# A change to a kernel

A Trainium2 kernel in raw Bass. Each change is traced through the code before it is run; then its result is given, and at the end why.

## The inputs

From the reference program:

~~~python
D_MODEL = 1024
BATCH = 1
SEQ = 256
DEPTH = 2
DEC_BATCH = 8
DEC_SEQ = 1
PAST_LEN = 2048
PAGE_SIZE = 128
N_A = DEPTH // 2
N_B = DEPTH - N_A
PLE_DIM = 256
CONV_W = 31
N_HEADS = 16
QK_NOPE = 64
QK_ROPE = 32
V_HEAD = 64
Q_LORA = 384
KV_LORA = 256
ROPE_THETA = 10000.0
SCALE = 1.0 / math.sqrt(QK_NOPE + QK_ROPE)
N_GROUPS = 4
EXPERTS_PER_GROUP = 8
N_EXPERTS = N_GROUPS * EXPERTS_PER_GROUP
TOP_K = 2
EXPERT_FF = 512
MOE_BLOCK = 128
Q_BLOCK = 128
EPS = 1e-6
kernel_name = 'yoco_conformer_mla_hmoe_step'
~~~

The reference program's inputs, by name, type and shape:

~~~text
x_prompt: float32 [1, 256, 1024]
x_sample: float32 [8, 1, 1024]
cache_conv: float32 [1, 8, 30, 1024]
cache_latent: float32 [160, 128, 256]
cache_kpe: float32 [160, 128, 32]
page_table: int32 [8, 16]
p_prompt: float32 [2, 1, 256, 256]
p_sample: float32 [2, 8, 1, 256]
g_mix: float32 [2, 1024]
g_ffn: float32 [2, 1024]
g_ple: float32 [2, 1024]
g_final: float32 [1024]
conv_w_in: float32 [1, 1024, 2048]
conv_b_in: float32 [1, 2048]
conv_w_dw: float32 [1, 31, 1024]
conv_b_dw: float32 [1, 1024]
conv_ln_g: float32 [1, 1024]
conv_ln_b: float32 [1, 1024]
conv_w_out: float32 [1, 1024, 1024]
conv_b_out: float32 [1, 1024]
g_kv_in: float32 [1024]
w_dkv: float32 [1024, 256]
g_kv_lat: float32 [256]
w_kr: float32 [1024, 32]
w_uk: float32 [256, 16, 64]
w_uv: float32 [256, 16, 64]
w_dq: float32 [1, 1024, 384]
g_q_lat: float32 [1, 384]
w_uq: float32 [1, 384, 1536]
w_o: float32 [1, 1024, 1024]
w_group: float32 [2, 1024, 4]
b_group: float32 [2, 4]
w_inner: float32 [2, 1024, 4, 8]
b_inner: float32 [2, 4, 8]
w_exp_gate: float32 [2, 32, 1024, 512]
w_exp_up: float32 [2, 32, 1024, 512]
w_exp_down: float32 [2, 32, 512, 1024]
w_ple_gate: float32 [2, 1024, 1024]
b_ple_gate: float32 [2, 1024]
w_ple_proj: float32 [2, 256, 1024]
~~~

## The kernel

This version passes the check below. Parts that the changes do not touch are left out, as marked.

~~~python
from contextlib import ExitStack
import concourse.bass as bass
from concourse import mybir
import numpy as np
F32 = mybir.dt.float32
BF16 = mybir.dt.bfloat16
I32 = mybir.dt.int32
U32 = mybir.dt.uint32
ALU = mybir.AluOpType
ACT = mybir.ActivationFunctionType
AX = mybir.AxisListType
P = 128
D = 1024
DC = D // P
SEQ = 256
NB = 8
T = SEQ + NB
TILES = [(0, P), (P, P), (SEQ, NB)]
PAST = 2048
PAGE = 128
PAGES = PAST // PAGE
CW = 31
CTX = CW - 1
H = 16
NOPE, ROPE, VH = 64, 32, 64
QL, KL = 384, 256
QC, KC = QL // P, KL // P
SCALE = float(1.0 / np.sqrt(NOPE + ROPE))
# ... lines 29 to 39 left out
PER = P // SLOT
# ... lines 41 to 47 left out
J = PAST // P
CACHE = J * (KL + ROPE)
UP = 2 * DC * FF
# ... lines 51 to 53 left out
SHIFT = SEQ + PER * (STEPS - 1)
# ... lines 55 to 67 left out
def constants():
    c = np.zeros((P, NCONST), np.float32)
    def put(name, rows, value):
        a, n = CONST[name]
        c[rows, a:a + n] = value
    i = np.arange(P)
    put("ident", slice(None), np.eye(P))
    put("before", slice(None), i[:, None] < i[None, :])
    diagonal = np.where(i[None, :] <= i[:, None], 0.0, NEG)
    put("mask", slice(None), np.concatenate([diagonal, np.zeros((P, P)), diagonal], axis=1))
    pos = np.concatenate([np.arange(SEQ), np.full(NB, PAST)]).astype(np.float32)
    half = ROPE // 2
# ... lines 80 to 82 left out
    both = np.concatenate([cos, cos, -sin, sin], axis=0)
    put("rope", slice(0, 64), both)
    put("rope", slice(64, 128), both)
    put("iota", slice(None), np.arange(WIDE)[None, :])
    put("steps", slice(None), SLOT * np.arange(1, 9)[None, :])
    put("valid", slice(None), np.stack([i < n for _, n in TILES], axis=1))
    put("heads", slice(None), (i[:, None] % 32) == np.arange(H)[None, :])
    put("own", slice(0, NB), (i[None, :] // H) == np.arange(NB)[:, None])
    put("sub", slice(None), (i % 8)[:, None])
    put("slot_of", slice(None), P * np.arange(E // PER)[None, :] + i[:, None])
    put("group_at", slice(None), WIDE * np.arange(GROUPS + 3)[None, :] - P)
    put("over_of", slice(None), SLOT * E + P * np.arange(MAX_OVER // PER)[None, :] + i[:, None])
    put("fold", slice(None), (i % SLOT)[:, None] == np.arange(SLOT)[None, :])
# ... lines 96 to 100 left out
        self.sem = ctx.enter_context(nc.semaphore(name))
        self.base = 0
    def at(self, n):
        return self.base + n
    def ended(self, n):
        self.base += n
def setup_state(nc, ctx):
    s = Names()
    def sb(name, shape, dt=F32):
        return ctx.enter_context(nc.sbuf_tensor(name, shape, dt))
    def sem(name, layer):
        return ctx.enter_context(nc.semaphore(f"{name}{layer}"))
# ... lines 113 to 116 left out
    s.uT = sb("uT", [P, DC, T])
# ... lines 118 to 125 left out
    s.ps = ctx.enter_context(nc.psum_tensor("ps", [P, 8, 512], F32))
# ... lines 127 to 134 left out
    s.sums = Count(ctx, nc, "sums")
# ... lines 136 to 183 left out
    s.second = Count(ctx, nc, "second")
# ... lines 185 to 207 left out
    for layer in range(2):
# ... lines 209 to 218 left out
        s.over_sems.append(ov)
# ... lines 220 to 223 left out
def col(s, name, rows=slice(None)):
    a, n = CONST[name]
    return s.const[rows, a:a + n]
# ... lines 227 to 234 left out
def turn(pe, s, g, pieces, banks=4):
    if g >= banks:
        sem = (s.turned_out_dve, s.turned_out_act)[g % 2]
        pe.wait_ge(sem.sem, (g - banks) // 2 + 1)
    for src, at in pieces:
# ... lines 240 to 242 left out
        last = pe.transpose(s.ps[0:m, 8 - banks + g % banks, at:at + n], src, col(s, "ident", slice(0, n))[:, 0:n])
    last.then_inc(s.turned.sem, 1)
def turned_copy(nc, engine, s, g, copies, banks=4, on_act=None):
    on_act = g % 2 == 1 if on_act is None else on_act
    engine.wait_ge(s.turned.sem, g + 1)
    bank = s.ps[:, 8 - banks + g % banks, :]
# ... lines 249 to 272 left out
def cols_of(m, n, at=0):
    return lambda bank: bank[0:m, at:at + n]
# ... lines 275 to 277 left out
def setup_stage(nc, s, io):
    with ExitStack() as ctx:
        rows = ctx.enter_context(nc.sbuf_tensor("vec_rows", [P, 2, P], F32))
# ... lines 281 to 284 left out
        for c in range(DC):
            groups.append(([(xin[0:n, i, c * P:(c + 1) * P], t0) for i, (t0, n) in enumerate(TILES)],
                           [(s.hT[:, c, :], cols_of(P, T))]))
        groups.append(([(rows[:, 0, :], 0), (rows[0:NVEC - P, 1, :], P)], [(s.vec[:], cols_of(P, NVEC))]))
        for half in range(2):
            groups.append(([(taps[:, (4 * half + c) * P:(4 * half + c + 1) * P], c * CW) for c in range(4)],
                           [(s.taps[:, 4 * half:4 * half + 4, :].rearrange("p c k -> p (c k)"),
                             cols_of(P, 4 * CW))]))
        with nc.Block() as block:
# ... lines 294 to 302 left out
            def _(act):
                def load(dst, src):
                    act.dma_start(dst, src).then_inc(s.small_in.sem, 16)
                load(rows[:, 0, :], io["vectors"][0:P])
                load(rows[0:NVEC - P, 1, :], io["vectors"][P:NVEC])
# ... lines 308 to 372 left out
    n.squares_on_act, n.squares_on_dve, n.sums, n.root_on_act, n.apply = \
# ... lines 374 to 377 left out
def conv_stage(nc, s, io, ctxT):
    with ExitStack() as ctx:
        def sb(name, shape):
            return ctx.enter_context(nc.sbuf_tensor(name, shape, F32))
# ... lines 382 to 398 left out
        odd = sb("odd", [P, 2, SEQ])
        moved = late[:, :].rearrange("p (q c k) -> p q c k", q=PER, c=DC)
        part = sb("sample_part", [P, DC, NB])
        norm = rms_norm(nc, s, s.hT, s.uT, VEC["g_mix"], sq)
# ... lines 403 to 406 left out
        for c in range(DC):
            groups.append(([(ctx_rows[:, i, c * P:(c + 1) * P], 120 * i) for i in range(2)],
                           [(ctxT[:, c, :], cols_of(P, NB * CTX))]))
        for i in range(2):
            for k in range(PLE // P):
                groups.append(([(pin[0:n, i, j, k * P:(k + 1) * P], t0) for j, (t0, n) in enumerate(TILES)],
                               [(s.pT[:, i, k, :], cols_of(P, T))]))
        s.groups += len(groups)
        with nc.Block() as block:
            @block.sync
            def _(sp):
# ... lines 418 to 423 left out
                for i in range(2):
                    early.append((pin[:, i, 0:2, :], io["p_prompt"][i, 0].rearrange("(i p) d -> p i d", p=P)))
                    early.append((pin[0:NB, i, 2, :], io["p_sample"][i].rearrange("b s d -> (b s) d")))
# ... lines 427 to 446 left out
            def _(pe):
                norm.sums(pe)
                for m in range(DC):
# ... lines 450 to 452 left out
                    for half in range(2):
                        a = half * D + m * P
                        for k in range(DC):
                            if m == 0 and half == 0:
                                pe.wait_ge(s.normed.sem, norm.ready(k))
                            last = pe.matmul(s.ps[:, 2 * (m % 2) + half, 0:T], w_in[:, k, a:a + P], s.uT[:, k, :],
# ... lines 459 to 466 left out
                for i in range(len(pe_chunks)):
# ... lines 468 to 471 left out
                    for j in range(STEPS):
                        for q in range(PER):
                            last = pe.matmul(s.ps[SLOT * q:SLOT * (q + 1), 4 + i, 0:SEQ], diag[:, i % 2, q, j, :],
                                             copies_of[:, i % 2, q, PER * j:PER * j + SEQ],
# ... lines 476 to 478 left out
            def _(act):
# ... lines 480 to 506 left out
                for i, c in enumerate(pe_chunks):
                    act.wait_ge(s.conv_tap.sem, s.conv_tap.at(i + 1))
                    b = VEC["b_dw"] + c
                    nc.scalar.activation(acc[:, c, 0:SEQ], s.ps[:, 4 + i, 0:SEQ], ACT.Identity, bias=s.vec[:, b:b + 1])
# ... lines 511 to 519 left out
            def _(dve):
# ... lines 521 to 547 left out
                for j, c in enumerate(dve_chunks):
                    dve.wait_ge(s.conv_z.sem, s.conv_z.at(c + 1))
                    b = VEC["b_dw"] + c
                    even = acc[:, c, 0:SEQ]
                    for k in range(CW):
                        w, out = s.taps[:, c, k:k + 1], (even, odd[:, j % 2, :])[k % 2]
                        if k == 0:
                            tap = V.tensor_scalar(out, z[:, c, 0:SEQ], w, s.vec[:, b:b + 1], ALU.mult, ALU.add)
                        elif k == 1:
                            if j >= 2:
                                dve.wait_ge(s.conv_acc.sem, s.conv_acc.at((j - 1) * (CW + 1)))
                            tap = V.tensor_scalar(out, z[:, c, k:k + SEQ], w, None, ALU.mult)
                        else:
                            dve.wait_ge(s.conv_acc.sem, s.conv_acc.at(n - 1))
                            tap = V.scalar_tensor_tensor(out=out, in0=z[:, c, k:k + SEQ], scalar=w, in1=out,
# ... lines 563 to 573 left out
                link(V.tensor_reduce(part[:], ctx4, AX.X, ALU.add))
# ... lines 575 to 583 left out
                new = acc[:, :, SEQ:T]
                link(V.tensor_tensor(new, z[:, :, CTX + SEQ:CTX + T],
                                     s.taps[:, :, CTX:CW].broadcast_to([P, DC, NB]), ALU.mult))
                link(V.tensor_tensor(new, new, part[:], ALU.add))
# ... lines 588 to 596 left out
        for half in range(2):
            four = range(4 * half, 4 * half + 4)
            groups.append(([(z[:, c, SEQ:SEQ + CTX], (c % 4) * P) for c in four],
                           [(tail[:, 512 * half:512 * half + 512], cols_of(CTX, 512))]))
            groups.append(([(z[:, c, CTX + SEQ:CTX + T], (c % 4) * P) for c in four],
                           [(last_rows[:, 512 * half:512 * half + 512], cols_of(NB, 512))]))
# ... lines 603 to 621 left out
        def silu(act):
# ... lines 623 to 627 left out
            for c in range(DC):
                act.wait_ge(s.gated.sem, s.gated.at(DC + c + 1))
                b = VEC["ln_b"] + c
                nc.scalar.activation(s.uT[:, c, :], acc[:, c, :], ACT.Silu, bias=s.vec[:, b:b + 1])\
# ... lines 632 to 647 left out
        project_residual(nc, s, w_out, s.uT, DC, bias=VEC["b_out"], before=mean_and_squares,
# ... lines 649 to 715 left out
def expert_up(pe, s, up, xT, bank, ready=None):
# ... lines 717 to 730 left out
def route_stage(nc, s, io, layer, m):
    with ExitStack() as ctx:
        def sb(name, shape, dt=F32):
            return ctx.enter_context(nc.sbuf_tensor(f"{name}{layer}", shape, dt))
        rows = m.u_rows
        later, owner = sb("later", [1, MAX_OVER, E]), sb("owner", [1, MAX_OVER])
        squares = rows[:, :, :].rearrange("p i d -> p (i d)")[:, 0:DC * T].rearrange("p (c t) -> p c t", c=DC)
# ... lines 738 to 760 left out
        b, blk, row = sb("b", [P, 2, 3]), sb("blk", [P, 2, 3]), m.row
        norm = rms_norm(nc, s, s.hT, s.uT, VEC["g_ffn"] + DC * layer, squares)
        g0 = s.groups
        groups = []
        for i, (t0, n) in enumerate(TILES):
            for half in range(2):
                dst = rows[0:n, i, :].rearrange("t (c p) -> t c p", c=DC)[:, :, 64 * half:64 * half + 64]
                groups.append(([(s.uT[:, c, t0:t0 + n], (c % 4) * P) for c in range(4 * half, 4 * half + 4)],
                               [(dst, lambda bank, n=n: bank[0:n, :].rearrange("t (p c) -> t c p", c=DC))]))
        def busy(pe, n):
            for k in range(n):
                pe.matmul(s.ps[:, 3, 0:T], s.ones[:], s.uT[:, k % DC, :], start=True, stop=True)
        with nc.Block() as block:
# ... lines 774 to 777 left out
            def _(pe):
                norm.sums(pe)
                for k in range(DC):
                    pe.wait_ge(s.normed.sem, norm.ready(k))
                    last = pe.matmul(s.ps[0:G + E, 2, 0:T], s.router[:, layer, k, :], s.uT[:, k, :],
# ... lines 783 to 786 left out
                for i, (t0, n) in enumerate(TILES):
                    last = pe.transpose(s.ps[0:n, 0, 64 * i:64 * i + G + E], logitsT[:, t0:t0 + n],
                                        col(s, "ident", slice(0, G + E))[:, 0:G + E])
# ... lines 790 to 829 left out
            def _(dve):
# ... lines 831 to 834 left out
                V.tensor_copy(counting[:, 1, :], col(s, "before"))
# ... lines 836 to 935 left out
                link(V.tensor_tensor(later[:], col(s, "iota", slice(0, 1))[:, 0:MAX_OVER]
# ... lines 937 to 949 left out
def select(nc, s, sel, rel, at, first=0):
# ... lines 951 to 953 left out
        last = nc.vector.tensor_scalar(sel[:, i, :], slots, rel[:, bass.ds(at + i, 1)], None, ALU.is_equal)
    yield last
    for i in range(3):
        last = nc.vector.scalar_tensor_tensor(out=sel[:, i, :], in0=slots, scalar=rel[:, bass.ds(at + 3 + i, 1)],
                                              in1=sel[:, i, :], op0=ALU.is_equal, op1=ALU.add)
    yield last
def weigh(nc, m, rows, parts, slot_of):
    for k in range(TOPK):
        last = nc.vector.scalar_tensor_tensor(out=parts[0:rows, k, :], in0=m.wide[0:rows, 1, k, :], scalar=slot_of,
                                              in1=m.wide[0:rows, 0, k, :], op0=ALU.is_equal, op1=ALU.mult)
    yield last
    yield nc.vector.tensor_tensor(parts[0:rows, 0, :], parts[0:rows, 0, :], parts[0:rows, 1, :], ALU.add)
# ... lines 966 to 969 left out
def dispatched(pe, s, m, f, bank, at=0):
    for c in (2 * f, 2 * f + 1):
        for t, (_, rows) in enumerate(TILES):
            last = pe.matmul(s.ps[:, bank, (c % 2) * WIDE + at:(c % 2 + 1) * WIDE], rows_of(m, t, c),
                             m.sel[0:rows, t, at:WIDE], start=(t == 0), stop=(t == 2))
    return last
def dispatch_copy(copy, s, xT, f, bank, at=0):
    return copy(xT[:, 2 * f:2 * f + 2, at:WIDE],
                s.ps[:, bank, :].rearrange("p (c t) -> p c t", c=2)[:, :, at:WIDE])
def first_inputs(s):
    return s.uT[:, :, :].rearrange("p c t -> p (c t)")[:, 0:DC * WIDE].rearrange("p (c t) -> p c t", c=DC)
def experts_stage(nc, s, io, layer, m):
    with ExitStack() as ctx:
        def sb(name, shape):
            return ctx.enter_context(nc.sbuf_tensor(f"{name}{layer}", shape, F32))
# ... lines 985 to 1011 left out
        def blocks_of(engine, n, block, quad_begins=None, quad_ends=None, after=None):
# ... lines 1013 to 1029 left out
        with nc.Block() as block:
# ... lines 1031 to 1074 left out
            def _(pe):
# ... lines 1076 to 1090 left out
                def widen(n):
# ... lines 1092 to 1094 left out
                    for k in range(TOPK):
                        for i, (t0, rows) in enumerate(TILES):
                            last = pe.matmul(s.ps[:, 6 + k, t0:t0 + rows], s.ones[0:rows, :], diag[0:rows, k, i, 0:rows],
# ... lines 1098 to 1177 left out
            def _(act):
# ... lines 1179 to 1181 left out
                def diagonal(source):
                    for k in range(TOPK):
                        for i, (_, rows) in enumerate(TILES):
                            last = nc.scalar.activation(diag[0:rows, k, i, 0:rows],
                                                        col(s, "ident", slice(0, rows))[:, 0:rows], ACT.Copy,
                                                        scale=source[0:rows, k, i:i + 1])
# ... lines 1188 to 1224 left out
                for c in range(DC):
                    act.wait_ge(s.added.sem, s.added.at(DC * (quads - 1) + c + 1))
                    gain = VEC["g_ple"] + DC * layer + c
                    nc.scalar.activation(s.uT[:, c, :], s.hT[:, c, :], ACT.Copy, scale=s.vec[:, gain:gain + 1])\
# ... lines 1229 to 1335 left out
def moe(nc, s, io, layer, on_sync=None):
    with ExitStack() as ctx:
        def sb(name, shape, dt=F32):
            return ctx.enter_context(nc.sbuf_tensor(f"{name}{layer}", shape, dt))
        m = Names()
        m.gates, m.row = sb("gates", [P, TOPK, 3]), sb("row", [P, TOPK, 3])
# ... lines 1342 to 1364 left out
def ple_stage(nc, s, io, layer, m, on_sync=None):
    last = layer == 1
    sums = 2 if last else 3
    v = ple_views(s)
    w, _ = ple_weights(s)
    with ExitStack() as ctx:
# ... lines 1371 to 1377 left out
        with nc.Block() as block:
# ... lines 1379 to 1381 left out
            def _(pe):
                def gate_products(c):
                    if c >= 2:
                        pe.wait_ge(s.scaled.sem, s.scaled.at(c - 1))
                    for k in range(DC):
                        mm = pe.matmul(s.ps[:, c % 2, 0:T], w[:, k, c * P:(c + 1) * P], s.uT[:, k, :],
# ... lines 1388 to 1392 left out
                def turn_rows(c):
# ... lines 1394 to 1398 left out
                    pe.transpose(s.ps[0:NB, 3, (c % 4) * P:(c % 4 + 1) * P], v.latent_in[:, c, SEQ:T],
# ... lines 1400 to 1425 left out
            def _(act):
# ... lines 1427 to 1441 left out
                if last:
# ... lines 1443 to 1450 left out
                    act.dma_start(io["out_y_prompt"][0, P:SEQ], y[:, 1, :]).then_inc(s.stores.sem, 16)
# ... lines 1452 to 1503 left out
def attention_weights(s):
    w = Names()
    at = [0]
    def part(slot, k, n):
        a = at[0]
        at[0] = a + k * n
        return up_room(s, slot)[:, a:a + k * n].rearrange("p (k n) -> p k n", k=k)
    w.kr = part(0, DC, 2 * ROPE)
    w.dkv = part(0, DC, KL)
    w.dq = part(0, DC, QL)
    w.uk = part(0, KC, H * NOPE)
    at[0] = 0
    w.uq = part(1, QC, H * P)
    w.uv = part(1, KC, H * VH)
    at[0] = 0
    w.o = part(PLE_SLOT, DC, D)
    return w
def load_attention(sp, s, io, w):
# ... lines 1522 to 1525 left out
    load(w.kr[:, :, 0:ROPE], io["w_kr"].rearrange("(k p) n -> p k n", p=P), 0)
    load(w.dq, io["w_dq"][0].rearrange("(k p) n -> p k n", p=P), 1)
    uq = w.uq.rearrange("p k (h n) -> p k h n", n=P)
    src = io["w_uq"][0].rearrange("(k p) (h n) -> p k h n", p=P, n=NOPE + ROPE)
    for k in range(QC):
        load(uq[:, k, :, 0:NOPE + ROPE], src[:, k], 2)
    load(w.uk, io["w_uk"].rearrange("(k p) h n -> p k (h n)", p=P), 3)
    load(w.uv, io["w_uv"].rearrange("(k p) h n -> p k (h n)", p=P), 3)
def dense(pe, s, bank, w, a, m, xT, kc, cols=slice(0, T), ready=None):
# ... lines 1535 to 1538 left out
        last = pe.matmul(s.ps[0:m, bank, 0:n], w[:, k, a:a + m], xT[:, k, cols], start=(k == 0), stop=(k == kc - 1))
# ... lines 1540 to 1586 left out
def mla_stage(nc, s, io):
    w = attention_weights(s)
    with ExitStack() as ctx:
        def sb(name, shape, stack=ctx, dt=F32):
            return stack.enter_context(nc.sbuf_tensor(name, shape, dt))
        cT = sb("cT", [P, KC, T])
        kpe = sb("kpeT", [ROPE, T])
        oT = sb("oT", [P, DC, T])
        c_new = sb("c_new", [NB, KL])
        qlat = sb("qlat", [P, KC, NB, 32])
        idx = sb("cache_rows", [P, NB], dt=I32)
        top, total = sb("s_max", [P, NB]), sb("s_sum", [P, NB])
        prompt = ExitStack()
        at = [0]
        def part(rows, *shape):
            a, n = at[0], int(np.prod(shape))
            at[0] = a + n
            names = "abc"[:len(shape)]
            split = f"p ({' '.join(names)}) -> p {' '.join(names)}"
            return s.w_ple[0:rows, :, :].rearrange("p k n -> p (k n)")[:, a:a + n]\
                .rearrange(split, **dict(zip(names[1:], shape[1:])))
        QT = part(NOPE + ROPE, H, T)
        KT = part(NOPE + ROPE, H, SEQ)
        qpe = part(ROPE, NB, 32)
        probs = part(P, 2, 3 * P), part(P, 2, 3 * P)
        q_pairs = part(P, H // 2, 2 * NB)
        a = CACHE + H * VH
        V = up_room(s, 0)[:, CACHE:a], up_room(s, 1)[:, CACHE:a]
        scores = up_room(s, 0)[:, UP - 3 * P:UP], up_room(s, 1)[:, a:a + 3 * P]
        rope = CONST["rope"][0]
        def roped(dst, bank, at, width=T, per_token=None):
            def result(V_, bank, link):
                cos = s.const[at:at + ROPE, rope:rope + T]
                sin = s.const[at + ROPE:at + 2 * ROPE, rope:rope + T]
                link(V_.tensor_tensor(tmp[at:at + ROPE, 0, :], bank[at:at + ROPE, 0:T], cos, ALU.mult))
                link(V_.tensor_tensor(tmp[at:at + ROPE, 1, :], bank[at + ROPE:at + 2 * ROPE, 0:T], sin, ALU.mult))
                add = V_.tensor_tensor(dst, tmp[at:at + ROPE, 0, :], tmp[at:at + ROPE, 1, :], ALU.add)
                if per_token is None:
                    return add
                link(add)
                return V_.tensor_tensor(dst, dst, per_token, ALU.mult)
            return result
        early = ExitStack()
        tmp = sb("rope_parts", [P, 2, T], early)
        raw = sb("latent_raw", [P, KC, T], early)
        raw_q = sb("query_latent_raw", [P, QC, T], early)
        rstd2 = sb("latent_rstd", [P, T], early)
# ... lines 1634 to 1642 left out
        half = ROPE // 2
# ... lines 1644 to 1650 left out
        def pool_part(pool):
# ... lines 1652 to 1654 left out
            G_.tensor_copy(w.kr[:, :, ROPE:ROPE + half], w.kr[:, :, half:ROPE])
            G_.tensor_copy(w.kr[:, :, ROPE + half:2 * ROPE], w.kr[:, :, 0:half]).then_inc(s.swapped.sem, 1)
# ... lines 1657 to 1659 left out
            G_.tensor_copy(idx[:], pagesf[:])
            G_.memset(qlat[:], 0.0)
            G_.memset(qpe[:], 0.0)
# ... lines 1663 to 1665 left out
            a = NOPE + ROPE
            G_.tensor_copy(uq[:, :, a:a + half], uq[:, :, NOPE + half:a])
            G_.tensor_copy(uq[:, :, a + half:a + ROPE], uq[:, :, NOPE:NOPE + half])
# ... lines 1669 to 1683 left out
        def rotary_key(pe, b):
            pe.wait_ge(s.swapped.sem, s.swapped.at(1))
            return dense(pe, s, b, w.kr, 0, 2 * ROPE, v.latent_in, DC)
# ... lines 1687 to 1693 left out
        chunked(nc, s, [("dve", invert),
                        ("pe", lambda pe: pe.wait_ge(s.attn_in[0].sem, s.attn_in[0].at(32))),
                        latent(0), latent(1), ("dve", raw_squares),
                        ("job", rotary_key, roped(kpe[:], None, 0, per_token=s.rstd[0:ROPE, :])),
# ... lines 1698 to 1703 left out
        def query(h):
            rot = roped(QT[NOPE:NOPE + ROPE, h, :], None, NOPE)
# ... lines 1706 to 1709 left out
        def keys(j):
            def result(V_, bank, link):
                V_.tensor_copy(KT[0:NOPE, 2 * j, :], bank[0:NOPE, 0:SEQ])
                return V_.tensor_copy(KT[0:NOPE, 2 * j + 1, :], bank[NOPE:P, 0:SEQ])
            return ("job", lambda pe, b: dense(pe, s, b, w.uk, j * P, P, cT, KC, slice(0, SEQ)), result)
        def values(i, half):
            def products(pe, b):
                for k in range(KC):
                    last = pe.matmul(s.ps[:, b, :], cT[:, k, i * P:(i + 1) * P],
                                     w.uv[:, k, 512 * half:512 * half + 512], start=(k == 0), stop=(k == KC - 1))
                return last
            return ("job", products,
                    lambda V_, bank, link: V_.tensor_copy(V[i][:, 512 * half:512 * half + 512], bank))
        query_norm = rms_norm(nc, s, raw_q, cq, VEC["g_q"], sb("query_squares", [P, QC, T], early), chunks=QC)
        def queries_act(act):
            query_norm.squares_on_act()
            query_norm.root_on_act(act)
            nc.scalar.copy(KT[NOPE:NOPE + ROPE, :, :],
                           kpe[:, 0:SEQ].rearrange("p (a t) -> p a t", a=1).broadcast_to([ROPE, H, SEQ]))
        chunked(nc, s, [("dve", lambda dve: query_norm.squares_on_dve()),
                        ("pe", lambda pe: pe.wait_ge(s.attn_in[3].sem, s.attn_in[3].at(32))),
                        keys(0), keys(1), ("pe", query_norm.sums), keys(2), keys(3), ("dve", query_norm.apply)]
                + [keys(j) for j in range(4, H // 2)] + [query(h) for h in range(H)]
                + [values(i, half) for i in range(2) for half in range(2)], on_act=queries_act,
                act_results={H // 2 + h: lambda bank, h=h: nc.scalar.copy(QT[0:NOPE, h, :], bank[0:NOPE, 0:T])
                             for h in range(H)})
        early.close()
# ... lines 1737 to 1742 stand in the diff
        for j in range(H // 2):
            groups.append(([(w.uk[:, k, j * P:(j + 1) * P], k * P) for k in range(KC)],
                           [(ukT[:, j, :], cols_of(P, KL))]))
        for i, (t0, n) in enumerate(TILES):
            groups.append(([(cT[:, c, t0:t0 + n], c * P) for c in range(KC)],
                           [(rows[0:n, i, :], cols_of(n, KL))]))
        for i, (t0, n) in enumerate(TILES):
            groups.append(([(kpe[:, t0:t0 + n], 0)], [(kpe_rows[0:n, i, :], cols_of(n, ROPE))]))
        g0 = s.groups
        def turned(g):
            return (g + 1) // 2, g // 2
        with nc.Block() as block:
            @block.sync
            def _(sp):
                on_dve, on_act = turned(g0 + len(groups))
                sp.wait_ge(s.turned_out_dve.sem, on_dve)
                sp.wait_ge(s.turned_out_act.sem, on_act)
                out = [(io["out_latent_prompt"][0].rearrange("(i p) c -> p i c", p=P), rows[:, 0:2, :]),
                       (io["out_kpe_prompt"][0].rearrange("(i p) c -> p i c", p=P), kpe_rows[:, 0:2, :]),
                       (io["out_latent_sample"].rearrange("b s c -> (b s) c"), rows[0:NB, 2, :]),
# ... lines 1763 to 1766 left out
            def _(pool):
                load_cache(pool, s, io, caches, idx, 0)
            @block.tensor
            def _(pe):
                for k, (pieces, _) in enumerate(groups):
                    turn(pe, s, g0 + k, pieces)
                on_dve, on_act = turned(g0 + H // 2)
                pe.wait_ge(s.turned_out_dve.sem, on_dve)
                pe.wait_ge(s.turned_out_act.sem, on_act)
                pe.wait_ge(s.gated.sem, s.gated.at(1))
                for k in range(KC):
                    for j in range(H // 2):
                        a = (k * H + 2 * j) * NB
                        last = pe.matmul(s.ps[:, 0, a:a + 2 * NB], ukT[:, j, k * P:(k + 1) * P], q_pairs[:, j, :],
                                         start=True, stop=True)
                last.then_inc(s.pe.sem, 1)
            @block.scalar
            def _(act):
                for k, (_, copies) in enumerate(groups):
                    if (g0 + k) % 2 == 1:
# ... lines 1787 to 1792 stand in the diff
                last.then_inc(s.gated.sem, 1)
                for k, (_, copies) in enumerate(groups):
                    if (g0 + k) % 2 == 0:
                        turned_copy(nc, dve, s, g0 + k, copies)
                on_dve, on_act = turned(g0 + len(groups))
                dve.wait_ge(s.turned_out_dve.sem, on_dve)
# ... lines 1799 to 1804 stand in the diff
                    nc.vector.tensor_copy(qlat[:, k, :, 0:H].rearrange("p b h -> p h b"),
                                          s.ps[:, 0, a:a + H * NB].rearrange("p (h b) -> p h b", b=NB))
# ... lines 1807 to 1814 stand in the diff
        def loads(sp):
            first_up(sp, s, io, 1, 0)
            first_up(sp, s, io, 1, 1)
            load_ple_proj(sp, s, io, 1)
        project_residual(nc, s, w.o, oT, DC,
                         before=lambda pe: pe.wait_ge(s.attn_in[4].sem, s.attn_in[4].at(16)),
                         on_sync=loads)
def cache_views(s):
    rooms = up_room(s, 0), up_room(s, 1)
    return [(room[:, 0:J * KL].rearrange("p (j c) -> p j c", j=J),
             room[:, J * KL:CACHE].rearrange("p (j c) -> p j c", j=J)) for room in rooms]
def load_cache(pool, s, io, caches, idx, b):
    latent_rows = io["cache_latent"].rearrange("n (s a) c -> (n s) (a c)", a=J)
    kpe_rows = io["cache_kpe"].rearrange("n (s a) c -> (n s) (a c)", a=J)
    for dst, src in zip(caches[b % 2], (latent_rows, kpe_rows)):
# ... lines 1830 to 1836 stand in the diff
        pr, pT = probs
# ... lines 1838 to 1849 stand in the diff
            for q in range(4):
# ... lines 1851 to 1858 stand in the diff
        with nc.Block() as block:
            @block.gpsimd
            def _(pool):
                for b in range(1, NB):
                    if b >= 2:
                        pool.wait_ge(s.att_o.sem, s.att_o.at(b - 1))
                    load_cache(pool, s, io, caches, idx, b)
            @block.sync
            def _(sp):
                sp.wait_ge(s.stores.sem, s.stores.at(64))
            @block.tensor
            def _(pe):
                def turns(b, first, last):
                    for n in range(first, last):
                        turn(pe, s, first_of(b, n), groups_of(b)[n][0], 2)
                def head_scores(h):
                    if h >= 2:
                        pe.wait_ge(s.head_s.sem, s.head_s.at(h - 1))
                    for i, (a, n) in enumerate(tiles):
                        last = pe.matmul(s.ps[:, 2 + h % 2, a:a + n], QT[:, h, i * P:(i + 1) * P], KT[:, h, 0:n],
# ... lines 1879 to 1883 left out
                        pe.wait_ge(s.head_pt.sem, s.head_pt.at(h))
                    for k in range(3):
                        last = pe.transpose(s.ps[:, 4, k * P:(k + 1) * P], pr[:, h % 2, k * P:(k + 1) * P],
                                            col(s, "ident"))
                    last.then_inc(s.head_turned.sem, 1)
                def head_out(h):
                    pe.wait_ge(s.head_pt.sem, s.head_pt.at(h + 1))
                    if h >= 1:
                        pe.wait_ge(s.head_oe.sem, s.head_oe.at(h))
                    r = VH * (h % 2)
                    out = s.ps[r:r + VH, 5, :]
                    pe.matmul(out[:, 0:SEQ], V[0][:, h * VH:(h + 1) * VH], pT[:, h % 2, 0:SEQ],
                              start=True, stop=False)
                    pe.matmul(out[:, P:SEQ], V[1][:, h * VH:(h + 1) * VH], pT[:, h % 2, SEQ:3 * P],
                              start=False, stop=True).then_inc(s.head_o.sem, 1)
                def sample_scores(b):
                    done = g0 + per * (b + 1)
                    pe.wait_ge(s.turned_out_dve.sem, (done + 1) // 2)
                    pe.wait_ge(s.turned_out_act.sem, done // 2)
                    for k in range(KC):
# ... lines 1904 to 1912 stand in the diff
                    for i in range(4):
                        last = pe.transpose(s.ps[:, 0, i * P:(i + 1) * P], spr[:, i * P:(i + 1) * P], col(s, "ident"))
                    last.then_inc(s.att_turned.sem, 1)
                def sample_out(b):
                    pe.wait_ge(s.att_pt.sem, s.att_pt.at(b + 1))
                    if b >= 1:
                        pe.wait_ge(s.att_oe.sem, s.att_oe.at(b))
                    for i in range(4):
                        for g in range(PER):
                            last = pe.matmul(s.ps[32 * g:32 * g + 32, 1, 0:KL], spT[:, i, 32 * g:32 * g + 32],
                                             caches[b % 2][0][:, 4 * g + i, :], start=(i == 0), stop=(i == 3))
                    last.then_inc(s.att_o.sem, 1)
                for b in range(NB):
                    h = 2 * b
                    pe.wait_ge(s.cache_in[b % 2].sem, s.cache_in[b % 2].at(32 * (b // 2 + 1)))
                    turns(b, 0, 2)
# ... lines 1929 to 1945 stand in the diff
                sample_out(NB - 1)
            @block.vector
            def _(dve):
                link = chained(dve, s.dve)
                V_ = nc.vector
                def turns(b, first, last):
                    for n in range(first, last):
                        if first_of(b, n) % 2 == 0:
                            if b >= 1 and n < 2:
                                dve.wait_ge(s.att_qk.sem, s.att_qk.at(b))
                            turned_copy(nc, dve, s, first_of(b, n), groups_of(b)[n][1], 2)
                def head_mask(h):
                    dve.wait_ge(s.head_qk.sem, s.head_qk.at(h + 1))
                    if h >= 2:
                        dve.wait_ge(s.head_exp.sem, s.head_exp.at(h - 1))
                    V_.scalar_tensor_tensor(out=sc[h % 2][:, :], in0=s.ps[:, 2 + h % 2, 0:3 * P], scalar=SCALE,
                                            in1=col(s, "mask"), op0=ALU.mult, op1=ALU.add)\
                        .then_inc(s.head_s.sem, 1)
                    dve.wait_ge(s.head_s.sem, s.head_s.at(h + 1))
                    V_.tensor_reduce(mx[:, h % 2, 0:1], sc[h % 2][:, 0:P], AX.X, ALU.max)
                    link(V_.tensor_reduce(mx[:, h % 2, 1:2], sc[h % 2][:, P:3 * P], AX.X, ALU.max))
# ... lines 1967 to 1974 left out
                    last.then_inc(s.head_p.sem, 1)
                def head_copy(h):
                    dve.wait_ge(s.head_o.sem, s.head_o.at(h + 1))
                    r = VH * (h % 2)
                    V_.tensor_copy(oT[r:r + VH, h // 2, 0:SEQ], s.ps[r:r + VH, 5, 0:SEQ])\
                        .then_inc(s.head_oe.sem, 1)
                def sample_max(b):
                    dve.wait_ge(s.att_qk.sem, s.att_qk.at(b + 1))
                    link(V_.tensor_reduce(top[:, b:b + 1], s.ps[:, 0, :], AX.X, ALU.max))
                    V_.tensor_scalar(bias[:, b:b + 1], top[:, b:b + 1], -SCALE, None, ALU.mult)\
                        .then_inc(s.att_max.sem, 1)
                def sample_turned(b):
                    dve.wait_ge(s.att_turned.sem, s.att_turned.at(b + 1))
                    V_.tensor_copy(spT[:].rearrange("p i r -> p (i r)"), s.ps[:, 0, :]).then_inc(s.att_pt.sem, 1)
                def sample_copy(b):
                    dve.wait_ge(s.att_o.sem, s.att_o.at(b + 1))
                    V_.tensor_copy(ob[:, b, :], s.ps[:, 1, 0:KL]).then_inc(s.att_oe.sem, 1)
                for b in range(NB):
                    h = 2 * b
                    turns(b, 0, 2)
# ... lines 1995 to 2009 stand in the diff
                sample_copy(NB - 1)
                s.n_link = link.made[0]
            @block.scalar
            def _(act):
                def turns(b, first, last):
                    for n in range(first, last):
                        if first_of(b, n) % 2 == 1:
                            if b >= 1 and n < 2:
                                act.wait_ge(s.att_qk.sem, s.att_qk.at(b))
                            turned_copy(nc, act, s, first_of(b, n), groups_of(b)[n][1], 2)
                def head_exp(h):
                    act.wait_ge(s.head_max.sem, s.head_max.at(h + 1))
                    if h >= 2:
                        act.wait_ge(s.head_turned.sem, s.head_turned.at(h - 1))
                    for i, (a, n) in enumerate(tiles):
                        last = nc.scalar.activation(pr[:, h % 2, a:a + n], sc[h % 2][:, a:a + n], ACT.Exp,
                                                    bias=mx[:, h % 2, i:i + 1], accum_out=sm[:, h % 2, i:i + 1])
                    last.then_inc(s.head_exp.sem, 1)
                def head_turned(h):
                    act.wait_ge(s.head_turned.sem, s.head_turned.at(h + 1))
                    if h >= 2:
                        act.wait_ge(s.head_o.sem, s.head_o.at(h - 1))
                    nc.scalar.copy(pT[:, h % 2, :], s.ps[:, 4, 0:3 * P]).then_inc(s.head_pt.sem, 1)
                def sample_exp(b):
                    act.wait_ge(s.att_max.sem, s.att_max.at(b + 1))
                    if b >= 1:
                        act.wait_ge(s.att_turned.sem, s.att_turned.at(b))
                    nc.scalar.activation(spr[:], s.ps[:, 0, :], ACT.Exp, bias=bias[:, b:b + 1], scale=SCALE,
                                         accum_out=total[:, b:b + 1]).then_inc(s.att_exp.sem, 1)
                for b in range(NB):
# ... lines 2040 to 2051 stand in the diff
        for c in (s.head_qk, s.head_s, s.head_max, s.head_exp, s.head_p, s.head_turned, s.head_pt, s.head_o,
                  s.head_oe):
            c.ended(H)
        s.dve.ended(s.n_link)
        s.groups += per * NB
def sample_outputs(nc, s, io, w, cT, kpe, c_new, qlat, qpe, ob, top, total, oT):
    with ExitStack() as ctx:
        def sb(name, shape):
            return ctx.enter_context(nc.sbuf_tensor(name, shape, F32))
        s_new, s_all = sb("s_new", [NB, H]), sb("s_all", [NB, P])
        topT, sumT, alpha = sb("s_topT", [NB, PER, 32]), sb("s_sumT", [NB, PER, 32]), sb("s_alpha", [NB, PER, 32])
        best, p_new, den = sb("s_best", [NB, 32]), sb("s_p_new", [NB, 32]), sb("s_den", [NB, 32])
        tmp = sb("s_tmp", [NB, PER, 32])
        p_own = sb("s_p_own", [NB, NB, H])
        alphaT = sb("s_alphaT", [P, NB])
        picked = sb("s_picked", [P, NB, H])
        olat = sb("s_olat", [P, KC, NB * H])
        with nc.Block() as block:
            @block.sync
            def _(sp):
                first_down(sp, s, io, 1, 0)
                first_down(sp, s, io, 1, 1)
            @block.tensor
            def _(pe):
                pe.transpose(s.ps[0:NB, 0, 0:P], top[:], col(s, "ident"))
                pe.transpose(s.ps[0:NB, 0, P:2 * P], total[:], col(s, "ident"))
                for k in range(KC):
                    pe.matmul(s.ps[0:NB, 1, 0:NB * H].rearrange("c (b h) -> c b h", h=H), cT[:, k, SEQ:T],
                              qlat[:, k, :, 0:H], start=(k == 0), stop=False)
                pe.matmul(s.ps[0:NB, 1, 0:NB * H].rearrange("c (b h) -> c b h", h=H), kpe[:, SEQ:T], qpe[:, :, 0:H],
                          start=False, stop=True).then_inc(s.pe.sem, 1)
                pe.wait_ge(s.gated.sem, s.gated.at(1))
                pe.transpose(s.ps[:, 2, 0:NB], alpha[:].rearrange("b g h -> b (g h)"),
                             col(s, "ident", slice(0, NB))[:, 0:NB]).then_inc(s.pe.sem, 1)
                pe.wait_ge(s.gated.sem, s.gated.at(2))
                for k in range(KC):
                    out = s.ps[:, 3, k * P:(k + 1) * P]
                    pe.matmul(out, c_new[:, k * P:(k + 1) * P], p_own[:].rearrange("c b h -> c (b h)"),
                              start=True, stop=False)
                    for b in range(NB):
                        last = pe.matmul(out[:, b * H:(b + 1) * H], ob[:, b, k * P:(k + 1) * P], picked[:, b, :],
                                         start=False, stop=(b == NB - 1))
                last.then_inc(s.pe.sem, 1)
                pe.wait_ge(s.gated.sem, s.gated.at(3))
                for h in range(H):
                    r = VH * (h % 2)
                    for k in range(KC):
                        rhs = olat[:, k, :].rearrange("p (b h) -> p b h", h=H)[:, :, h]
                        last = pe.matmul(s.ps[r:r + VH, 4, (h // 2) * NB:(h // 2 + 1) * NB],
                                         w.uv[:, k, h * VH:(h + 1) * VH], rhs, start=(k == 0), stop=(k == KC - 1))
                last.then_inc(s.pe.sem, 1)
            @block.scalar
            def _(act):
# ... lines 2105 to 2108 left out
            def _(dve):
# ... lines 2110 to 2114 left out
                link(V_.tensor_tensor(s_all[:], s.ps[0:NB, 1, 0:P], col(s, "own", slice(0, NB)), ALU.mult))
# ... lines 2116 to 2130 left out
                link(V_.tensor_tensor(p_own[:], col(s, "own", slice(0, NB)).rearrange("c (b h) -> c b h", h=H),
# ... lines 2132 to 2142 left out
                V_.tensor_copy(oT[:, :, SEQ:T], s.ps[:, 4, 0:DC * NB].rearrange("p (j b) -> p j b", b=NB))
# ... lines 2144 to 2169 left out
_OUTS = [("y_prompt", (1, SEQ, D)), ("y_sample", (NB, 1, D)), ("conv_prompt", (1, 1, CTX, D)),
         ("conv_sample", (1, NB, CTX, D)), ("latent_prompt", (1, SEQ, KL)), ("kpe_prompt", (1, SEQ, ROPE)),
         ("latent_sample", (NB, 1, KL)), ("kpe_sample", (NB, 1, ROPE))]
# ... lines 2173 to 2192 left out
~~~

## The check

Each version is built for the chip and then run in the instruction-level simulator with its race detector on. The run must end, and the outputs must be finite and agree with the reference within bounds. A version can fail by a data race, a semaphore race, a deadlock, NaN or inf, wrong values, a read of memory that it has not written, or a refusal by the build. The simulator fills memory that was never written with NaN and refuses most reads of bytes that still belong to an earlier tile.

## Change 1, to the kernel above

~~~diff
--- before.py
+++ after.py
@@ -1737,6 +1737,8 @@
         rows = sb("latent_rows", [P, 3, KL], prompt)
         kpe_rows = s.rstd[:, 0:3 * ROPE].rearrange("p (i c) -> p i c", i=3)
         ccT = sb("cacheT", [P, KC, PAST], prompt)
+        qpe_of = s.uT[:, :, :].rearrange("p c t -> p (c t)")[:, PAST // PER:PAST // PER + NB * P]\
+            .rearrange("p (b j h) -> p b j h", j=PER, h=32)
         ukT = ccT[:, :, :].rearrange("p k t -> p (k t)")[:, 0:H // 2 * KL].rearrange("p (j c) -> p j c", c=KL)
         caches = cache_views(s)
         groups = []
@@ -1787,6 +1789,7 @@
                         turned_copy(nc, act, s, g0 + k, copies)
             @block.vector
             def _(dve):
+                nc.vector.memset(qpe_of[:], 0.0).then_inc(s.second.sem, 1)
                 for a in range(2):
                     last = nc.vector.tensor_copy(q_pairs[a * NOPE:(a + 1) * NOPE, :, a * NB:(a + 1) * NB],
                                                  QT[0:NOPE, a:H:2, SEQ:T])
@@ -1799,6 +1802,10 @@
                 dve.wait_ge(s.turned_out_act.sem, on_act)
                 nc.vector.tensor_copy(c_new[:], rows[0:NB, 2, :])
                 nc.vector.tensor_copy(qpe[:, :, 0:H].rearrange("p b h -> p h b"), QT[NOPE:NOPE + ROPE, :, SEQ:T])
+                dve.wait_ge(s.second.sem, s.second.at(1))
+                for j in range(PER):
+                    nc.vector.tensor_copy(qpe_of[ROPE * j:ROPE * (j + 1), :, j, 0:H].rearrange("p b h -> p h b"),
+                                          QT[NOPE:NOPE + ROPE, :, SEQ:T])
                 dve.wait_ge(s.pe.sem, s.pe.at(1))
                 for k in range(KC):
                     a = k * H * NB
@@ -1807,8 +1814,9 @@
         s.groups += len(groups)
         s.pe.ended(1)
         s.gated.ended(1)
+        s.second.ended(1)
         ob = w.uk.rearrange("p k n -> p (k n)").rearrange("p (b c) -> p b c", c=KL)
-        attention(nc, s, io, QT, KT, V, ccT, qlat, qpe, caches, idx, top, total, ob, oT, probs, scores)
+        attention(nc, s, io, QT, KT, V, ccT, qlat, qpe, caches, idx, top, total, ob, oT, probs, scores, qpe_of)
         s.stores.ended(64)
         prompt.close()
         sample_outputs(nc, s, io, w, cT, kpe, c_new, qlat, qpe, ob, top, total, oT)
@@ -1830,7 +1838,7 @@
         pool.indirect_dma_start(out=dst.rearrange("p j c -> p (j c)"), out_offset=None, in_=src,
                                 in_offset=bass.IndirectOffsetOnAxis(ap=idx[:, b:b + 1], axis=0))\
             .then_inc(s.cache_in[b % 2].sem, 16)
-def attention(nc, s, io, QT, KT, V, ccT, qlat, qpe, caches, idx, top, total, ob, oT, probs, sc):
+def attention(nc, s, io, QT, KT, V, ccT, qlat, qpe, caches, idx, top, total, ob, oT, probs, sc, qpe_of):
     with ExitStack() as ctx:
         def sb(name, shape):
             return ctx.enter_context(nc.sbuf_tensor(name, shape, F32))
@@ -1838,12 +1846,12 @@
         mx = sb("row_max", [P, 2, 2])
         sm = sb("row_sum", [P, 2, 2])
         tiles = [(0, P), (P, 2 * P)]
-        cpT = s.uT[0:ROPE, :, :].rearrange("p c t -> p (c t)")[:, 0:PAST]
+        cpT = s.uT[:, :, :].rearrange("p c t -> p (c t)")[:, 0:PAST // PER]
         spr = sb("s_probs", [P, 512])
         spT = sb("s_probsT", [P, PER, P])
         bias = sb("s_bias", [P, NB])
         g0 = s.groups
-        per = 12
+        per = 9
         def groups_of(b):
             c, r = caches[b % 2]
             out = []
@@ -1851,8 +1859,8 @@
                 for k in range(KC):
                     out.append(([(c[:, 4 * q + j, k * P:(k + 1) * P], j * P) for j in range(4)],
                                 [(ccT[:, k, 512 * q:512 * q + 512], cols_of(P, 512))]))
-                out.append(([(r[:, 4 * q + j, :], j * P) for j in range(4)],
-                            [(cpT[:, 512 * q:512 * q + 512], cols_of(ROPE, 512))]))
+            out.append(([(r[:, 4 * q:4 * q + 4, :].rearrange("p j c -> p (j c)"), q * P) for q in range(4)],
+                        [(cpT, cols_of(P, 512))]))
             return out
         def first_of(b, group):
             return g0 + per * b + group
@@ -1904,9 +1912,10 @@
                         for g in range(PER):
                             pe.matmul(s.ps[32 * g:32 * g + 32, 0, :], qlat[:, k, b, :],
                                       ccT[:, k, 512 * g:512 * g + 512], start=(k == 0), stop=False)
-                    for g in range(PER):
-                        last = pe.matmul(s.ps[32 * g:32 * g + 32, 0, :], qpe[:, b, :],
-                                         cpT[:, 512 * g:512 * g + 512], start=False, stop=True)
+                    for j in range(PER):
+                        for g in range(PER):
+                            last = pe.matmul(s.ps[32 * g:32 * g + 32, 0, j * P:(j + 1) * P], qpe_of[:, b, j, :],
+                                             cpT[:, g * P:(g + 1) * P], start=False, stop=(j == PER - 1))
                     last.then_inc(s.att_qk.sem, 1)
                 def sample_turn(b):
                     pe.wait_ge(s.att_exp.sem, s.att_exp.at(b + 1))
@@ -1929,17 +1938,17 @@
                     head_scores(h)
                     if b >= 1:
                         sample_turn(b - 1)
-                    turns(b, 2, 4)
+                    turns(b, 2, 3)
                     head_scores(h + 1)
                     if b >= 1:
                         sample_out(b - 1)
-                    turns(b, 4, 6)
+                    turns(b, 3, 5)
                     head_turn(h)
+                    turns(b, 5, 6)
+                    head_out(h)
                     turns(b, 6, 8)
-                    head_out(h)
-                    turns(b, 8, 10)
                     head_turn(h + 1)
-                    turns(b, 10, 12)
+                    turns(b, 8, 9)
                     head_out(h + 1)
                     sample_scores(b)
                 sample_turn(NB - 1)
@@ -1995,15 +2004,15 @@
                     head_mask(h)
                     if b >= 1:
                         sample_turned(b - 1)
-                    turns(b, 2, 4)
+                    turns(b, 2, 3)
                     if b >= 1:
                         sample_copy(b - 1)
                     head_divide(h)
                     head_mask(h + 1)
-                    turns(b, 4, 8)
+                    turns(b, 3, 6)
                     head_divide(h + 1)
                     head_copy(h)
-                    turns(b, 8, 12)
+                    turns(b, 6, 9)
                     head_copy(h + 1)
                     sample_max(b)
                 sample_turned(NB - 1)
@@ -2040,12 +2049,12 @@
                     h = 2 * b
                     turns(b, 0, 2)
                     head_exp(h)
-                    turns(b, 2, 6)
+                    turns(b, 2, 5)
                     head_turned(h)
                     head_exp(h + 1)
-                    turns(b, 6, 10)
+                    turns(b, 5, 8)
                     head_turned(h + 1)
-                    turns(b, 10, 12)
+                    turns(b, 8, 9)
                     sample_exp(b)
         for c in (s.att_qk, s.att_exp, s.att_turned, s.att_pt, s.att_o, s.att_oe, s.att_max):
             c.ended(NB)
~~~

### Trace

1. The diff, in order.
- `mla_stage`: new view `qpe_of` of `s.uT`, flat columns 512 to 1536, shaped (b, j, h).
- Vector stream: `memset` of `qpe_of` with an increment of `s.second`; later a wait and PER copies from `QT[64:96]`.
- `s.second.ended(1)`, and a new argument to `attention`.
- `attention`: `cpT` becomes [128, 512] of `s.uT`; `per` goes from 12 to 9; the four rope groups become one, `n = 8`.
- `sample_scores`: 16 rope products into bank 0, K = 128.
- `turns` ranges move on PE, DVE and ACT (banks 6 and 7, `turned`, `turned_out_*`).

2. Shapes and room. `s.uT` holds DC*T = 8*264 = 2112 floats per partition. `cpT` takes 0 to 511. `qpe_of` takes 512 to 512+1024 = 1536, and 8*4*32 = 1024. The two views are disjoint and in bounds, and no allocation grows. PER is 4 here: `spT` has PER blocks against a 512-column bank, and 32*PER is P.

3. Does the packed layout give the same scores? The source `r[:, 4*q:4*q+4, :]` flattened is [128, 128], with column 32j+c. Its transpose at column 128q gives cpT[32j+c, 128q+p] = r[p, 4q+j, c]. The old target column was 512q+128j+p. The new product for (j, g) writes `s.ps[32g:32g+32, 0, j*P:(j+1)*P]` from `cpT[:, g*P:(g+1)*P]`. For g=0, j=0 it reads r[p,0,:]; for g=2, j=1 it reads r[p,9,:]; for g=3, j=3 it reads r[p,15,:]. The latent groups put cache row 4q+j at the same column of `ccT`. The indices agree.

4. Do the foreign 96 rows of the contraction vanish? `qpe_of[:, b, j, :]` is nonzero only in partitions 32j to 32j+31, heads 0 to 15, because each copy writes `qpe_of[ROPE*j:ROPE*(j+1), :, j, 0:H]` over a full memset. The source `QT[64:96, :, 256:264]` is [32, 16, 8] and the rearranged target is [32, 16, 8]. Zero multiplies written cache values, since all 128 rows of `cpT` come from the transpose. Heads 16 to 31 are zero, as in `qpe`. Each copy has one SBUF input, starting at 64, and outputs starting at 0, 32, 64 and 96, so the two-input quadrant rule is not touched.

5. Accumulation. With k=0, `start=True` covers all 512 columns of each quadrant of bank 0, and k=1 adds. The new products have `start=False` and add into 128-column parts whose bits are set. `stop` is true only for j=3, leaving columns 0 to 383 without their own stop. The Trainium skill's PSUM page says `last_mm` behaves as 0x0, with no observable effect. In `sample_outputs` the products over `b` also stop only on the last column slice, and that form runs in the checked version. The values are complete at the increment: it sits on the last matmul, and matmuls finish in program order.

6. Memset against the copies on DVE. The memset increments `s.second`; `dve.wait_ge(s.second.sem, s.second.at(1))` precedes the four copies. The base moves by one afterwards, matching one increment. The four copies touch different partitions. Their visibility to PE in `attention` rests on the end of the Block, on which the plain copies into `qpe` and `c_new` also rely. Any other users of `s.second` would be in left-out lines, but `Count` bases chain across stages and nothing else printed in this block touches it.

7. Is something live in `uT` when the memset runs? The old `cpT` used only partitions 0 to 31, so rows 32 to 127 and the earlier time are new. In this block PE reads `w.uk`, `cT`, `kpe`, `ukT` and `q_pairs`; the sync stores read `rows` and `kpe_rows` in `s.rstd`. After attention, `sample_outputs` uses `cT`, `kpe`, `ob`, `olat` and `oT`, and the projection uses `oT`. `cq` and `v.latent_in` have left-out definitions, but their readers in `mla_stage` are in the earlier `chunked` blocks. No printed reader loses its data.

8. Parity with an odd `per`. Engines are chosen by `first_of(b, n) % 2`, so for odd b the roles swap. `sample_scores` waits for (done+1)//2 even and done//2 odd copies, exact for any `done`: with g0=0, b=0, done=9 gives 5 and 4; b=7, done=72 gives 36 and 36. `turn` waits for (g-2)//2+1, which is the copy of g-2 at the same parity. Groups 0 and 1 lie on different engines for any parity, so each engine meets the `att_qk` wait before overwriting `ccT`. Group 8, the `cpT` writer, comes later on whichever engine has it.

9. Are all nine groups visited once? PE: 0-2, 2-3, 3-5, 5-6, 6-8, 8-9. DVE: 0-2, 2-3, 3-6, 6-9. ACT: 0-2, 2-5, 5-8, 8-9. Each covers 0 to 8.

10. Can the new order deadlock, with either parity?
- Turn 2 needs copy 0, behind `att_qk` of the previous batch.
- Turn 4 needs copy 2: on DVE after `sample_turned(b-1)`, whose transpose PE has issued; on ACT after `head_exp(h)`.
- `head_turn(h)` needs the divide, behind `sample_copy(b-1)`; `sample_out(b-1)` is already issued.
- Turn 5 needs copy 3, after `head_mask(h+1)` on DVE; those scores are issued.
- `head_out(h)` needs ACT `head_turned(h)`, behind copies up to 4; turns 3 and 4 precede it.
- Turn 7 needs copy 5: on ACT after `head_exp(h+1)`, on DVE in 3-6; turn 5 is issued.
- `head_turn(h+1)` needs `head_divide(h+1)`, behind copies up to 5.
- Turn 8 needs copy 6: DVE does it after `head_copy(h)`, fed by the issued `head_out(h)`.
- `head_out(h+1)` needs ACT copies up to 7, issued before it.
- For b=0 the sample terms drop out; for b=7 the tail is as before.
No cycle appears.

11. Cache reuse. The gather for b waits for `att_o.at(b-1)`, after `sample_out(b-2)`, and group 8 of b-2 was transposed before that on PE. Bank 0 is rewritten after `att_pt` of b-1, waited for in `sample_out(b-1)`.

12. Weighing. No fault is found. The riskiest new access is the memset of all 128 partitions of `uT` one block earlier, closed by the printed readers of that block; left-out view definitions keep a small doubt. Next is the odd group count, closed by `(done + 1) // 2` and `done // 2`. The forecast is that the version passes.

Verdict before the run: it passes the check (chance of passing: 88 in 100).

### Result

The version passed the check. It also gave the right result on a Trainium2 chip.

## Why change 1 passed

A near version failed with a data race:

~~~text
PsumBankConflict: PSUM bank conflict (core 0): PE WRITE(ps) and the earlier PE WRITE(ps) both use PSUM bank 0, partitions 0-31, and nothing orders them: the earlier instruction is PE instruction #2685 and engine PE is only synchronized with PE instructions through #2674. PSUM collision: two Tensor Engine matmuls from different row tiles (stationary operands at SBUF partitions 0 and 32, tiling mode 32x32) write the same PSUM bank quadrant (partitions 0-31 and 0-31) without ordering. The PE array runs different row tiles of one tiling mode concurrently; on trn2 this is NRT error 1004 (PSUM_COLLISION) at 4 or more fp32 columns per matmul and silently wrong sums at 1-2 columns.
[cut]
~~~

From that version to this one (the hunks that bear on the fault; 4 others are left out):

~~~diff
--- before.py
+++ after.py
@@ -1738,4 +1738,6 @@
         kpe_rows = s.rstd[:, 0:3 * ROPE].rearrange("p (i c) -> p i c", i=3)
         ccT = sb("cacheT", [P, KC, PAST], prompt)
+        qpe_of = s.uT[:, :, :].rearrange("p c t -> p (c t)")[:, PAST // PER:PAST // PER + NB * P]\
+            .rearrange("p (b j h) -> p b j h", j=PER, h=32)
         ukT = ccT[:, :, :].rearrange("p k t -> p (k t)")[:, 0:H // 2 * KL].rearrange("p (j c) -> p j c", c=KL)
         caches = cache_views(s)
@@ -1788,4 +1790,5 @@
             @block.vector
             def _(dve):
+                nc.vector.memset(qpe_of[:], 0.0).then_inc(s.second.sem, 1)
                 for a in range(2):
                     last = nc.vector.tensor_copy(q_pairs[a * NOPE:(a + 1) * NOPE, :, a * NB:(a + 1) * NB],
@@ -1799,6 +1802,8 @@
                 dve.wait_ge(s.turned_out_act.sem, on_act)
                 nc.vector.tensor_copy(c_new[:], rows[0:NB, 2, :])
+                nc.vector.tensor_copy(qpe[:, :, 0:H].rearrange("p b h -> p h b"), QT[NOPE:NOPE + ROPE, :, SEQ:T])
+                dve.wait_ge(s.second.sem, s.second.at(1))
                 for j in range(PER):
-                    nc.vector.tensor_copy(qpe[ROPE * j:ROPE * (j + 1), :, 0:H].rearrange("p b h -> p h b"),
+                    nc.vector.tensor_copy(qpe_of[ROPE * j:ROPE * (j + 1), :, j, 0:H].rearrange("p b h -> p h b"),
                                           QT[NOPE:NOPE + ROPE, :, SEQ:T])
                 dve.wait_ge(s.pe.sem, s.pe.at(1))
@@ -1908,8 +1914,7 @@
                                       ccT[:, k, 512 * g:512 * g + 512], start=(k == 0), stop=False)
                     for j in range(PER):
-                        rows = slice(ROPE * j, ROPE * (j + 1))
                         for g in range(PER):
-                            last = pe.matmul(s.ps[32 * g:32 * g + 32, 0, j * P:(j + 1) * P], qpe[rows, b, :],
-                                             cpT[rows, g * P:(g + 1) * P], start=False, stop=True)
+                            last = pe.matmul(s.ps[32 * g:32 * g + 32, 0, j * P:(j + 1) * P], qpe_of[:, b, j, :],
+                                             cpT[:, g * P:(g + 1) * P], start=False, stop=(j == PER - 1))
                     last.then_inc(s.att_qk.sem, 1)
                 def sample_turn(b):
~~~

The easiest place to break was the rope part of `sample_scores`. The packed `cpT` holds j at partitions 32j to 32j+31, while all four j add into the same quadrant g of bank 0.

The near version sliced the operands, `qpe[rows, b, :]` and `cpT[rows, g * P:(g + 1) * P]`, so the contraction started at partition 0, 32, 64 or 96. Its message names stationary operands at 0 and 32, mode 32x32, both writing bank 0, partitions 0-31. That is likely j=0 and j=1 at g=0. Their columns, 0 to 127 and 128 to 255, are disjoint, but the rule is per bank and quadrant. The message states it, and the Trainium skill's PSUM page agrees: different row tiles may not access one bank at once, and software must order them.

Here `qpe_of[:, b, j, :]` and `cpT[:, g * P:(g + 1) * P]` span 128 partitions, so no product sits in a row tile of its own. `memset(qpe_of[:], 0.0)`, ordered before the copies by `s.second`, makes the other 96 rows contribute zero. The kernel before the change was protected by 32-row `qpe` and `cpT`, always starting at partition 0.

The trace in hindsight. The forecast was right. Steps 3, 4 and 5 decided the values: the packed indices, the zeros in the 96 foreign rows, and the flags. The trace noted K = 128 in step 1 but never asked what four row offsets writing one bank quadrant would do, so the main risk stayed untested; step 12 ranked the memset of `uT` first instead. Steps 6 and 7 rested partly on left-out lines: any other users of `s.second`, and the definitions of `cq` and `v.latent_in`. The pass settles the lifetime of `uT`, the odd group count and the new order as far as the check goes. The right result on the chip also supports step 5's reading of the missing stops.

To carry over. When small-K matmuls are repacked along the partitions, list each operand's start partition against the PSUM bank and quadrant it writes. Disjoint columns do not separate different row tiles; full-height operands with a zeroed stationary side do avoid them, provided the other side is fully written.
